# A change to a kernel

A Trainium2 kernel in Tile for eight cores. Each change is traced through the code before it is run; then its result is given, and at the end why.

## The inputs

From the reference program:

~~~python
D_MODEL = 2048
BATCH = 1
SEQ = 512
DEPTH = 1
EPS = 1e-6
D_MIX = 2 * D_MODEL
CONV_K = 4
CHUNK = 128
SSD_WIDTH = D_MIX // 2
SSD_HEAD_DIM = 64
SSD_HEADS = SSD_WIDTH // SSD_HEAD_DIM
SSD_GROUPS = 8
SSD_STATE = 128
SSD_XBC = SSD_WIDTH + 2 * SSD_GROUPS * SSD_STATE
LRU_WIDTH = D_MIX // 4
LRU_BLOCKS = 16
LRU_BLOCK = LRU_WIDTH // LRU_BLOCKS
LRU_C = 8.0
MLSTM_WIDTH = D_MIX // 4
MLSTM_HEADS = 4
MLSTM_HEAD_DIM = MLSTM_WIDTH // MLSTM_HEADS
MLSTM_QKV_BLOCK = 4
MLSTM_NBLK = MLSTM_WIDTH // MLSTM_QKV_BLOCK
MLSTM_KSCALE = MLSTM_HEAD_DIM ** -0.5
D_FF = ((8 * D_MODEL + 3 * 256 - 1) // (3 * 256)) * 256
IN_SIZES = (SSD_WIDTH, SSD_XBC, SSD_HEADS, LRU_WIDTH, LRU_WIDTH, MLSTM_WIDTH, MLSTM_WIDTH)
D_IN = sum(IN_SIZES)
IN_SPLITS = [sum(IN_SIZES[:i + 1]) for i in range(len(IN_SIZES) - 1)]
kernel_name = "hymba_ssd_rglru_mlstm_hybrid"
_first_inputs = setup_float32
_narrow_inputs = setup_float32
~~~

The reference program's inputs, by name, type and shape, before any split over the cores:

~~~text
x: bfloat16 [1, 512, 2048]
norm1_w: bfloat16 [1, 2048]
w_in: bfloat16 [1, 2048, 10272]
ssd_conv_w: bfloat16 [1, 4, 4096]
ssd_conv_b: bfloat16 [1, 4096]
ssd_dt_bias: bfloat16 [1, 32]
ssd_a_log: bfloat16 [1, 32]
ssd_d: bfloat16 [1, 32]
ssd_norm_w: bfloat16 [1, 2048]
lru_conv_w: bfloat16 [1, 4, 1024]
lru_conv_b: bfloat16 [1, 1024]
lru_w_a: bfloat16 [1, 16, 64, 64]
lru_b_a: bfloat16 [1, 1024]
lru_w_x: bfloat16 [1, 16, 64, 64]
lru_b_x: bfloat16 [1, 1024]
lru_lambda: bfloat16 [1, 1024]
ml_conv_w: bfloat16 [1, 4, 1024]
ml_conv_b: bfloat16 [1, 1024]
ml_w_q: bfloat16 [1, 256, 4, 4]
ml_w_k: bfloat16 [1, 256, 4, 4]
ml_w_v: bfloat16 [1, 256, 4, 4]
ml_w_if: bfloat16 [1, 3072, 8]
ml_b_if: bfloat16 [1, 8]
ml_norm_w: bfloat16 [1, 1024]
w_out: bfloat16 [1, 4096, 2048]
norm2_w: bfloat16 [1, 2048]
w_gate_up: bfloat16 [1, 2048, 11264]
w_down: bfloat16 [1, 5632, 2048]
norm_f_w: bfloat16 [2048]
~~~

## The kernel

This version passes the check below. Parts that the changes do not touch are left out, as marked.

~~~python
import numpy as np
from concourse import mybir
import concourse.bass as bass
BF = mybir.dt.bfloat16
F32 = mybir.dt.float32
AF = mybir.ActivationFunctionType
ALU = mybir.AluOpType
AX = mybir.AxisListType
ALL = [list(range(8))]
C8 = ("core_a", "core_b", "hbm")
EPS = 1e-6
def input_shard_spec():
# ... lines 13 to 30 left out
def kernel(tc, ins, outs):
    nc = tc.nc
    out = outs[0]
    V, S, G, T = nc.vector, nc.scalar, nc.gpsimd, nc.tensor
    I = {k: v for k, v in ins.items()}
# ... lines 36 to 43 left out
    mix = mes.enter_context(tc.tile_pool(name="mix", bufs=1))
    def ps():
        return pp.tile([128, 512], F32, name="ps", tag="ps")
    def psb():
        return pp.tile([128, 1024], BF, name="psb", tag="ps")
    def new(shape, dt, name, tag=None):
        return pool.tile(shape, dt, name=name, tag=tag or name)
    def mnew(shape, dt, name, tag=None, bufs=None):
        return mix.tile(shape, dt, name=name, tag=tag or name, bufs=bufs)
# ... lines 53 to 59 stand in the diff
        tc.add_manual_dep(dma.ins, ins.ins.name, mybir.DependencyInfo(mybir.DependencyClass.Sync, mybir.DependencyReason.DATA), reason="pace")
    ident = new([128, 128], BF, "ident")
    G.memset(ident[:], 1.0)
    G.affine_select(out=ident[:], in_=ident[:], pattern=[[1, 128]], compare_op=ALU.is_equal, fill=0.0, base=0, channel_multiplier=-1)
    onesb = new([128, 128], BF, "onesb")
    V.memset(onesb[:], 1.0)
    onesf = new([128, 128], F32, "onesf")
    V.memset(onesf[:], 1.0)
# ... lines 68 to 70 left out
    nstg = new([16, 128], BF, "nstg")
    S.dma_start(out=nstg[:], in_=I["norm1_w"][0].rearrange("(k p) -> k p", p=128))
    xr = new([128, 4, 2048], BF, "xr", tag="R32")
    xv = x.rearrange("(c p) d -> p c d", p=128)
    nc.sync.dma_start(out=xr[:, :, 0:512], in_=xv[:, :, 0:512])
    pid = nc.sync.partition_id()
    p1 = (pid // 2) * 2 + 1 - pid % 2
    wi1 = new([128, 16, 704], BF, "wi1", tag="BIG1")
    wil = new([128, 16, 128], BF, "wil")
    wiz = new([128, 16, 256], BF, "wiz", tag="BIG2")
    wig = new([128, 16, 256], BF, "wig", tag="BIG3")
    wdtp = new([128, 16, 4], BF, "wdtp")
    def ldw(dst, src, mul, n, ks=slice(0, 16)):
        return nc.sync.dma_start(out=dst, in_=w_in[:, ks, bass.ds(pid * mul + src, n)])
    def ldx(q):
        nc.sync.dma_start(out=xr[:, :, 512 * q:512 * q + 512], in_=xv[:, :, 512 * q:512 * q + 512])
    ldx(1)
    ldw(wi1[:, 0:8, 0:128], 8224, 128, 128, slice(0, 8))
    ldx(2)
# ... lines 90 to 96 stand in the diff
        D(out=stg[row:row + n, :], in_=src)
# ... lines 98 to 108 stand in the diff
    lds(51, 1, ssb[:, bass.ds(pid * 128 + 3072, 128)])
    lds(26, 4, ssc[:, bass.ds(pid * 256, 128)])
    lds(30, 4, ssc[:, bass.ds(pid * 256 + 128, 128)])
# ... lines 112 to 118 stand in the diff
    bif = I["ml_b_if"]
# ... lines 120 to 137 stand in the diff
    bdm = mnew([128, 32, 4], BF, "bdm")
    G.memset(bdm[:], 1.0)
    G.affine_select(out=bdm[:], in_=bdm[:], pattern=[[-4, 32], [0, 4]], compare_op=ALU.is_ge, fill=0.0, base=0, channel_multiplier=1)
    G.affine_select(out=bdm[:], in_=bdm[:], pattern=[[4, 32], [0, 4]], compare_op=ALU.is_ge, fill=0.0, base=3, channel_multiplier=-1)
    upf = new([128, 128], F32, "upf")
# ... lines 143 to 148 stand in the diff
            G.dma_start(out=dcolb[64 * hh:64 * hh + 64, j:j + 1],
                        in_=I["ssd_d"][0:1, 2 * j + hh:2 * j + hh + 1].broadcast_to([64, 1]))
    lwa = mnew([128, 128], BF, "lwa")
    lwx = mnew([128, 128], BF, "lwx")
    G.memset(lwa[:], 0.0)
    G.memset(lwx[:], 0.0)
# ... lines 155 to 160 stand in the diff
    wguv = I["w_gate_up"][0].rearrange("(r j p) n -> p j r n", j=2, p=128)
    def ldg(dst, j):
        ds_ = []
        for u in range(2):
            ds_.append(D(out=dst[:, :, 640 * u:640 * u + 640], in_=wguv[:, j, :, bass.ds(pid * 704 + 5632 * u, 640)]))
        for u in range(2):
            ds_.append(D(out=dst[:, :, 1280 + 64 * u:1344 + 64 * u], in_=wguv[:, j, :, bass.ds(pid * 704 + 5632 * u + 640, 64)]))
        return ds_
# ... lines 169 to 175 stand in the diff
        G.memset(hl[:], 0.0)
        V.tensor_copy(hb_[:, 0:n], src)
        V.tensor_copy(hl[:, 0:n], hb_[:, 0:n])
        V.tensor_tensor(hl[:, 32:32 + n], src, hl[:, 0:n], ALU.subtract)
        p = ps()
        T.transpose(p[0:64, 0:128], hl[:], identf[:])
        r = pool.tile([64, 128], BF, name="rows", tag="rows", bufs=1)
        V.tensor_copy(r[:], p[0:64, 0:128])
        return r
    def rowbc(src, dgt):
        V.tensor_tensor(dgt[:].rearrange("p (c t) -> p c t", c=4), identf[:].unsqueeze(1).broadcast_to([128, 4, 128]),
                        src.unsqueeze(2).broadcast_to([128, 4, 128]), ALU.mult)
        p = ps()
        T.matmul(p[:], onesf[:], dgt[:], start=True, stop=True)
        return p
    def rowbcb(src, dgt):
        for c in range(4):
            V.tensor_scalar(dgt[:, 128 * c:128 * c + 128], ident[:], src[:, c:c + 1], None, ALU.mult)
        p = ps()
        T.matmul(p[:], onesb[:], dgt[:], start=True, stop=True)
        return p
    xT = new([128, 16, 512], BF, "xT", tag="XT")
    ssq = new([128, 4, 4], F32, "ssq")
    PE, DV, AC = mybir.EngineType.PE, mybir.EngineType.DVE, mybir.EngineType.Activation
    rs = new([128, 4], F32, "rs")
    hbf = new([128, 16], F32, "hbf")
    aneg = new([128, 4], F32, "aneg")
    sp = new([128, 8], F32, "sp")
# ... lines 204 to 210 stand in the diff
    hq = mnew([128, 2, 128], BF, "hq")
    gw = mnew([128, 2, 16], BF, "gw")
    def mmk(acc, w, ks):
        for k in ks:
            T.matmul(acc[:], w[:, k, :], xT[:, k, :], start=(k == 0), stop=(k == 15))
    def diags(name, eng):
        for i in range(4):
# ... lines 218 to 274 stand in the diff
        p = ps()
        mmk(p, w, range(16))
        return p
    def vconv(src, wc, bc):
        acc = fslot("cacc")
        V.tensor_scalar(acc[:], src[:, 4:516], cols[:, wc + 3:wc + 4], cols[:, bc:bc + 1], ALU.mult, ALU.add)
        for kk in range(3):
            V.scalar_tensor_tensor(acc[:], src[:, 1 + kk:513 + kk], cols[:, wc + kk:wc + kk + 1], acc[:], ALU.mult, ALU.add)
        return acc
    def conv(src, name):
        p = ps()
        for kk in range(4):
            T.matmul(p[:], cw[:, cwi[name] + kk, :], src[:, 1 + kk:513 + kk], start=(kk == 0), stop=(kk == 3))
        return p
    def cumsum(src, n, name):
        p = ps()
        for c in range(4):
            for c2 in range(c + 1):
                T.matmul(p[:, n * c:n * c + n], upf[:] if c2 == c else onesf[:], src[:, c2, :],
                         start=(c2 == 0), stop=(c2 == c))
        t = new([128, 4 * n], F32, name)
        V.tensor_copy(t[:], p[:, 0:4 * n])
        return t
    bank = {0: (0, 0), 1: (1, 0), 3: (1, 384), 2: (2, 0)}
    off = {0: 0, 1: 512, 3: 896, 2: 1024}
    spans = [(0, 0, 512), (1, 512, 512), (2, 1024, 256)]
    def scores(lhs, rhs, nk):
        banks = [ps(), ps(), ps()]
        for j in range(4):
            b, o = bank[j]
            w = 512 - 128 * j
            for n in range(nk):
                T.matmul(banks[b][:, o:o + w], lhs(n)[:, 128 * j:128 * j + 128], rhs(n)[:, 128 * j:512], start=(n == 0), stop=(n == nk - 1))
        return banks
    def colsum(dst, src, last):
        for c in range(4):
# ... lines 311 to 317 stand in the diff
            n = cc.remote_dma_broadcast_einops(dst, src, remote_sem=sem, repeat=PAT)
            cc.wait_inc(sem, n, acquire=[dst])
# ... lines 320 to 358 stand in the diff
            T.matmul(pg[:, 16 * c:16 * c + 16], mx[:, 4 + 128 * c:132 + 128 * c], gw[:, 1, :], start=False, stop=True)
        gmine = mnew([128, 8, 8], F32, "gmine")
# ... lines 361 to 415 stand in the diff
            V.tensor_reduce(vs[:, n:n + 1], wq4[:, 3 * n + 2, :], AX.X, ALU.add)
# ... lines 417 to 471 stand in the diff
            for i in range(2):
                c = 2 * half + i
# ... lines 474 to 500 stand in the diff
            banks = [ps(), ps(), ps()]
            e = mnew([128, 1280], BF, "E", bufs=2)
            for j in (0, 1, 3, 2):
                b, o = bank[j]
                for c in range(j, 4):
                    v = banks[b][:, o + 128 * (c - j):o + 128 * (c - j) + 128]
                    T.matmul(v, sel[:, 4 * c + h, :], csrows[:], start=True, stop=(c > j))
# ... lines 508 to 511 left out
            V.tensor_tensor(prs[h][:], e[:], sc[:], ALU.mult)
        def headB(h):
            jt, hh = h // 2, h % 2
            if hh == 0:
                py[jt] = ps()
            y = py[jt][64 * hh:64 * hh + 64]
            for j in range(4):
# ... lines 519 to 531 stand in the diff
                T.matmul(pn[m][:, 128 * j:512], vv[:, j, 128 * m:128 * m + 128], prm[:, off[j]:off[j] + 512 - 128 * j], start=(j == 0), stop=(j == 3))
        pd = ps()
        for c in range(4):
            for j in range(c + 1):
                T.matmul(pd[:, c:c + 1], prm[:, off[j] + 128 * (c - j):off[j] + 128 * (c - j) + 128], onesb[:, 0:1], start=(j == 0), stop=(j == c))
        mst = new([128, 4, 4], F32, "mst")
        V.scalar_tensor_tensor(mst[:, 0, :], pd[:, 0:4], -1.0, en[:], ALU.mult, ALU.max)
        V.tensor_tensor(mst[:, 0, :], pd[:, 0:4], mst[:, 0, :], ALU.max)
        V.scalar_tensor_tensor(mst[:, 1, :], mst[:, 0, :], EPS, mst[:, 0, :], ALU.mult, ALU.mult)
        sqm = [bslot("sqm"), bslot("sqm")]
        for m in range(2):
# ... lines 543 to 550 stand in the diff
                T.matmul(pvv[:, 4 * m + c:4 * m + c + 1], sqm[m][:, 128 * c:128 * c + 128], onesb[:, 0:1], start=True, stop=True)
# ... lines 552 to 558 stand in the diff
        S.activation(lth[:], lt[0][:], AF.Tanh, scale=sp[:, 3:4], bias=sp[:, 3:4])
        la2 = fslot("la2")
# ... lines 561 to 621 stand in the diff
                if first:
                    T.matmul(ph[j][:], ident[:], xoT[:, j, :], start=True, stop=False)
# ... lines 624 to 632 stand in the diff
                T.matmul(pv[:, 4 * j + c:4 * j + c + 1], sqs[j][:, 128 * c:128 * c + 128], onesb[:, 0:1], start=True, stop=True)
        V.tensor_scalar(mst[:, 3, :], pv[:, 0:4], 1.0 / 256, EPS, ALU.mult, ALU.add)
        V.scalar_tensor_tensor(mst[:, 3, :], pv[:, 4:8], 1.0 / 256, mst[:, 3, :], ALU.mult, ALU.add)
        rpow(mst[:, 3, :])
        pyr = rowbcb(mst[:, 3, :], bslot("dgb"))
        for j in range(2):
# ... lines 639 to 647 stand in the diff
        return ffn.tile(shape, dt, name=name, tag=name, bufs=bufs)
    hwA = new([128, 8, 512], BF, "hwA", tag="XT")
    hwB = new([128, 8, 520], BF, "hwB", tag="MX")
    hT = new([128, 2, 512], BF, "hT")
    with tc.collective(replica_groups=ALL, shared_outs=[hwA[:], hwB[:]], sems=2) as cc:
        sems = cc.sems
        def ag(dst, src, sem):
            n = cc.remote_dma_broadcast_einops(dst, src, remote_sem=sem, repeat="R p f -> S p R f")
            cc.wait_inc(sem, n, acquire=[dst])
# ... lines 657 to 659 left out
        for j in range(2):
            V.tensor_scalar(hw[j][:, 0:512], ph[j][:], cols[:, 16 + j:17 + j], None, ALU.mult)
            if j == 0:
                ag(hwA[:], hw[0][:], sems[0])
# ... lines 664 to 669 left out
        ag(hwB[:], hw[1][:], sems[1])
# ... lines 671 to 678 left out
        after(nc.sync.dma_start(out=wd[:, 5 * r:5 * r + 5, :], in_=wdv[r, 0:640, :].rearrange("(j p) n -> p j n", p=128)), stred)
    after(nc.sync.dma_start(out=wdt, in_=wdv[:, 640:704, :].rearrange("r p n -> p r n")), stred)
# ... lines 681 to 685 left out
    def ag(cc, dst, src, sem):
        n = cc.remote_dma_broadcast_einops(dst, src, remote_sem=sem, repeat="R p f -> S p R f")
        cc.wait_inc(sem, n, acquire=[dst])
# ... lines 689 to 692 left out
    with tc.collective(replica_groups=ALL, shared_outs=[a[:] for a in acts] + [actt], sems=6) as cc:
        def finish_ff(f, pgt, pup):
# ... lines 695 to 703 left out
            ag(cc, acts[f][:] if f < 5 else actt[0:64], a[0:n], cc.sems[f])
        first = [(ps(), ps()) for _ in range(3)]
# ... lines 706 to 736 left out
    with tc.collective(replica_groups=ALL, shared_outs=[fin[:]], sems=4) as cc:
        for c in range(4):
# ... lines 739 to 750 left out
            ag(cc, fin[:, c], fo[:], cc.sems[c])
# ... lines 752 to 759 left out
~~~

## The check

Each version is built for the chip and then run in the instruction-level simulator with its race detector on. The run must end, and the outputs must be finite and agree with the reference within bounds. A version can fail by a data race, a semaphore race, a deadlock, NaN or inf, wrong values, a read of memory that it has not written, or a refusal by the build. The simulator fills memory that was never written with NaN and refuses most reads of bytes that still belong to an earlier tile. Tile gives a tile its slot at its first write; tiles of one tag take their slots in the order in which the code first writes them, while other ready work may be reordered; a deadlock over slots is found when the kernel is built.

## Change 1, to the kernel above

~~~diff
--- before.py
+++ after.py
@@ -53,7 +53,7 @@
     def t512(dt, name):
         return mix.tile([128, 512], F32, name=name, tag="f", bufs=8)
     def fslot(name):
-        return mix.tile([128, 512], F32, name=name, tag="f", bufs=9)
+        return mix.tile([128, 512], F32, name=name, tag="f", bufs=8)
     def bslot(name):
         return mix.tile([128, 512], BF, name=name, tag="b", bufs=6)
     def after(dma, ins):
@@ -90,7 +90,9 @@
     ldx(3)
     ldw(wi1[:, 8:16, 0:128], 8224, 128, 128, slice(8, 16))
     ldw(wdtp[:], 6144, 4, 4)
+    stg0 = new([8, 128], BF, "stg0")
     stg = new([64, 128], BF, "stg")
+    V.memset(stg[:], 0.0)
     mlc, ssc, mlb, ssb = I["ml_conv_w"][0], I["ssd_conv_w"][0], I["ml_conv_b"], I["ssd_conv_b"]
     D = nc.sync.dma_start
     def lds(row, n, src):
@@ -98,11 +100,15 @@
     wq4 = mnew([128, 6, 4], BF, "wq4")
     wif = mnew([128, 3, 8], BF, "wif")
     hb = new([128, 16], BF, "hb")
-    lds(18, 4, mlc[:, bass.ds(pid * 128, 128)])
-    lds(46, 1, mlb[:, bass.ds(pid * 128, 128)])
+    S.dma_start(out=hb[:, 0:4], in_=I["ssd_dt_bias"][0:1, :].broadcast_to([128, 4]))
+    S.dma_start(out=hb[:, 4:8], in_=I["ssd_a_log"][0:1, :].broadcast_to([128, 4]))
+    S.dma_start(out=stg0[5:6, :], in_=I["lru_lambda"][:, :])
+    D(out=stg0[0:4, :], in_=mlc[:, bass.ds(pid * 128, 128)])
+    D(out=stg0[4:5, :], in_=mlb[:, bass.ds(pid * 128, 128)])
     for n, nm in enumerate(["ml_w_q", "ml_w_k", "ml_w_v"]):
         D(out=wq4[:, n, :], in_=I[nm][0].rearrange("n c d -> (n c) d")[bass.ds(pid * 128, 128), :])
     D(out=wif[:], in_=I["ml_w_if"][0].rearrange("(n c) g -> c n g", n=3)[bass.ds(pid * 128, 128)])
+    ldw(wi1[:, :, 128:256], 4096, 128, 128)
     lds(34, 4, ssc[:, bass.ds(pid * 128 + 2048, 128)])
     lds(38, 4, ssc[:, bass.ds(pid * 128 + 3072, 128)])
     lds(50, 1, ssb[:, bass.ds(pid * 128 + 2048, 128)])
@@ -112,7 +118,13 @@
     lds(48, 2, ssb[:, bass.ds(pid * 256, 256)].rearrange("o (h c) -> (o h) c", h=2))
     lds(22, 4, mlc[:, bass.ds(p1 * 128, 128)])
     lds(47, 1, mlb[:, bass.ds(p1 * 128, 128)])
-    ldw(wi1[:, :, 128:256], 4096, 128, 128)
+    lds(16, 2, I["norm2_w"][0].rearrange("(k p) -> k p", p=128))
+    lds(42, 4, I["lru_conv_w"][0])
+    lds(52, 1, I["lru_conv_b"][:, :])
+    lds(53, 1, I["lru_b_a"][:, :])
+    lds(54, 1, I["lru_b_x"][:, :])
+    lds(56, 2, I["ssd_norm_w"][0].rearrange("(k p) -> k p", p=128))
+    lds(58, 1, I["ml_norm_w"][:, :])
     ldw(wi1[:, :, 256:384], 5120, 128, 128)
     for n, nm in enumerate(["ml_w_q", "ml_w_k", "ml_w_v"]):
         D(out=wq4[:, 3 + n, :], in_=I[nm][0].rearrange("n c d -> (n c) d")[bass.ds(p1 * 128, 128), :])
@@ -120,18 +132,8 @@
     ghead = pid // 2
     D(out=hb[:, 8:9], in_=bif[0:1, bass.ds(ghead, 1)].broadcast_to([128, 1]))
     D(out=hb[:, 9:10], in_=bif[0:1, bass.ds(ghead + 4, 1)].broadcast_to([128, 1]))
-    xo = mnew([128, 4, 256], BF, "xo", tag="xd")
+    xo = new([128, 4, 256], BF, "xo", tag="hT")
     D(out=xo[:], in_=xv[:, :, bass.ds(pid * 256, 256)])
-    S.dma_start(out=hb[:, 0:4], in_=I["ssd_dt_bias"][0:1, :].broadcast_to([128, 4]))
-    S.dma_start(out=hb[:, 4:8], in_=I["ssd_a_log"][0:1, :].broadcast_to([128, 4]))
-    S.dma_start(out=stg[16:18, :], in_=I["norm2_w"][0].rearrange("(k p) -> k p", p=128))
-    S.dma_start(out=stg[42:46, :], in_=I["lru_conv_w"][0])
-    S.dma_start(out=stg[52:53, :], in_=I["lru_conv_b"][:, :])
-    S.dma_start(out=stg[53:54, :], in_=I["lru_b_a"][:, :])
-    S.dma_start(out=stg[54:55, :], in_=I["lru_b_x"][:, :])
-    S.dma_start(out=stg[55:56, :], in_=I["lru_lambda"][:, :])
-    S.dma_start(out=stg[56:58, :], in_=I["ssd_norm_w"][0].rearrange("(k p) -> k p", p=128))
-    S.dma_start(out=stg[58:59, :], in_=I["ml_norm_w"][:, :])
     mneg = new([128, 128], BF, "mneg")
     G.memset(mneg[:], 0.0)
     G.affine_select(out=mneg[:], in_=mneg[:], pattern=[[1, 128]], compare_op=ALU.is_ge, fill=-1e30, base=0, channel_multiplier=-1)
@@ -143,6 +145,12 @@
     G.affine_select(out=upf[:], in_=onesf[:], pattern=[[1, 128]], compare_op=ALU.is_ge, fill=0.0, base=0, channel_multiplier=-1)
     mexp = new([128, 4], F32, "mexp")
     G.memset(mexp[:], -0.5)
+    sel = new([64, 16, 128], BF, "sel")
+    G.memset(sel[:], 1.0)
+    evs = {}
+    for nm in ("mx", "B", "C", "xs0", "xs1", "lx"):
+        evs[nm] = mnew([128, 516], BF, "ev" + nm)
+        G.memset(evs[nm][:, 0:4], 0.0)
     dcolb = new([128, 2], BF, "dcolb")
     for j in range(2):
         for hh in range(2):
@@ -155,6 +163,8 @@
     for b in range(2):
         G.dma_start(out=lwa[64 * b:64 * b + 64, 64 * b:64 * b + 64], in_=I["lru_w_a"][0, b])
         G.dma_start(out=lwx[64 * b:64 * b + 64, 64 * b:64 * b + 64], in_=I["lru_w_x"][0, b])
+    G.affine_select(out=sel[0:32], in_=sel[0:32], pattern=[[1, 16], [0, 128]], compare_op=ALU.is_equal, fill=0.0, base=0, channel_multiplier=-1)
+    G.affine_select(out=sel[32:64], in_=sel[32:64], pattern=[[1, 16], [0, 128]], compare_op=ALU.is_equal, fill=0.0, base=0, channel_multiplier=-1)
     wfb = new([128, 256], BF, "wfb")
     G.dma_start(out=wfb[:], in_=I["norm_f_w"].rearrange("(o n) -> o n", o=1).broadcast_to([128, 256]))
     wgA = new([128, 8, 1408], BF, "wgA")
@@ -169,7 +179,6 @@
     cols = new([128, 64], F32, "cols")
     hcols = new([128, 64], F32, "hcols")
     identf = new([128, 128], F32, "identf")
-    sel = new([64, 16, 128], BF, "sel")
     def hilo(src, n):
         hl = pool.tile([128, 64], F32, name="hl", tag="hl", bufs=1)
         hb_ = pool.tile([128, 16], BF, name="hib", tag="hib", bufs=1)
@@ -204,7 +213,7 @@
     rbc = mnew([128, 512], F32, "rbc")
     cw = mnew([128, 16, 128], BF, "cw")
     cwi = {"mx": 0, "mxp": 4, "B": 8, "C": 12}
-    cwc = {"mx": 18, "mxp": 22, "B": 34, "C": 38}
+    cwc = {"mx": 60, "mxp": 22, "B": 34, "C": 38}
     wbd = mnew([128, 6, 128], BF, "wbd")
     wife = mnew([128, 3, 8, 2], BF, "wife")
     wbt = mnew([128, 6, 128], BF, "wbt")
@@ -218,57 +227,57 @@
             eng.tensor_scalar(cw[:, cwi[name] + i, :], ident[:], cols[:, cwc[name] + i:cwc[name] + i + 1], None, ALU.mult)
     def mkbd(n):
         V.tensor_tensor(wbd[:, n, :].rearrange("p (a b) -> p a b", b=4), bdm[:], wq4[:, n, :].unsqueeze(1).broadcast_to([128, 32, 4]), ALU.mult)
-    with tc.manual_schedule(engines={PE, DV, AC}):
-        V.tensor_copy(identf[:], ident[:])
-        p = psb()
-        T.transpose(p[:, 0:16], nstg[:], ident[0:16, 0:16])
-        V.tensor_copy(cols[:, 0:16], p[:, 0:16])
-        pmx = ps()
-        for q in range(4):
-            for kk in range(4):
-                k = 4 * q + kk
-                p = psb()
-                for c in range(4):
-                    T.transpose(p[:, 128 * c:128 * c + 128], xr[:, c, 128 * k:128 * k + 128], ident[:])
-                if kk % 2 == 0:
-                    V.tensor_scalar(xT[:, k, :], p[:, 0:512], cols[:, k:k + 1], None, ALU.mult)
-                else:
-                    S.activation(xT[:, k, :], p[:, 0:512], AF.Copy, scale=cols[:, k:k + 1])
-            if q >= 1:
-                mmk(pmx, wi1[:, :, 0:128], range(4 * q - 4, 4 * q))
+    POOL = mybir.EngineType.Pool
+    es2 = ExitStack()
+    es2.enter_context(tc.manual_schedule(engines={PE, DV, AC, POOL}))
+    V.tensor_copy(identf[:], ident[:])
+    p = psb()
+    T.transpose(p[:, 0:16], nstg[:], ident[0:16, 0:16])
+    V.tensor_copy(cols[:, 0:16], p[:, 0:16])
+    pmx = ps()
+    def stats(q):
+        for c in range(4):
+            junk = bslot("junk")
+            if c < 2:
+                S.activation(junk[:], xr[:, c, 512 * q:512 * q + 512], AF.Square, accum_out=ssq[:, c, q:q + 1])
+            else:
+                V.scalar_tensor_tensor(junk[:], xr[:, c, 512 * q:512 * q + 512], 1.0, xr[:, c, 512 * q:512 * q + 512],
+                                       ALU.mult, ALU.mult, accum_out=ssq[:, c, q:q + 1])
+    for q in range(4):
+        if q == 3:
+            stats(q)
+            V.tensor_reduce(rs[:], ssq[:], AX.X, ALU.add)
+            V.tensor_scalar(rs[:], rs[:], 1.0 / 2048, EPS, ALU.mult, ALU.add)
+            G.tensor_tensor(rs[:], rs[:], mexp[:], ALU.pow)
+        for kk in range(4):
+            k = 4 * q + kk
+            p = psb()
             for c in range(4):
-                junk = bslot("junk")
-                if c < 2:
-                    S.activation(junk[:], xr[:, c, 512 * q:512 * q + 512], AF.Square, accum_out=ssq[:, c, q:q + 1])
-                else:
-                    V.scalar_tensor_tensor(junk[:], xr[:, c, 512 * q:512 * q + 512], 1.0, xr[:, c, 512 * q:512 * q + 512],
-                                           ALU.mult, ALU.mult, accum_out=ssq[:, c, q:q + 1])
-            if q == 1:
-                V.memset(sel[:], 1.0)
-                G.affine_select(out=sel[0:32], in_=sel[0:32], pattern=[[1, 16], [0, 128]], compare_op=ALU.is_equal, fill=0.0, base=0, channel_multiplier=-1)
-                G.affine_select(out=sel[32:64], in_=sel[32:64], pattern=[[1, 16], [0, 128]], compare_op=ALU.is_equal, fill=0.0, base=0, channel_multiplier=-1)
-        V.tensor_reduce(rs[:], ssq[:], AX.X, ALU.add)
-        V.tensor_scalar(rs[:], rs[:], 1.0 / 2048, EPS, ALU.mult, ALU.add)
-        G.tensor_tensor(rs[:], rs[:], mexp[:], ALU.pow)
-        V.tensor_copy(hbf[:, 0:8], hb[:, 0:8])
-        S.activation(aneg[:], hbf[:, 4:8], AF.Exp)
-        pst_ = psb()
-        T.transpose(pst_[:, 0:59], stg[0:59, :], ident[0:59, 0:59])
-        V.tensor_copy(cols[:, 16:59], pst_[:, 16:59])
-        S.activation(sp[:, 0:1], cols[:, 55:56], AF.Softplus, scale=-1.0)
-        mmk(pmx, wi1[:, :, 0:128], range(12, 16))
-        p = rowbcb(rs[:], bslot("dgb"))
-        V.tensor_copy(rbc[:], p[:])
-        mx = mnew([128, 516], BF, "mx")
-        G.memset(mx[:, 0:4], 0.0)
-        mxev = V.tensor_tensor(mx[:, 4:516], pmx[:], rbc[:], ALU.mult)
-        diags("mx", V)
+                T.transpose(p[:, 128 * c:128 * c + 128], xr[:, c, 128 * k:128 * k + 128], ident[:])
+            if kk % 2 == 0:
+                V.tensor_scalar(xT[:, k, :], p[:, 0:512], cols[:, k:k + 1], None, ALU.mult)
+            else:
+                S.activation(xT[:, k, :], p[:, 0:512], AF.Copy, scale=cols[:, k:k + 1])
+        if q >= 1:
+            mmk(pmx, wi1[:, :, 0:128], range(4 * q - 4, 4 * q))
+        if q < 3:
+            stats(q)
+    p = psb()
+    T.transpose(p[:, 0:6], stg0[0:6, :], ident[0:6, 0:6])
+    V.tensor_copy(cols[:, 60:64], p[:, 0:4])
+    V.tensor_copy(cols[:, 59:60], p[:, 4:5])
+    V.tensor_copy(cols[:, 55:56], p[:, 5:6])
+    diags("mx", V)
+    mmk(pmx, wi1[:, :, 0:128], range(12, 16))
+    prb = rowbcb(rs[:], bslot("dgb"))
+    S.activation(rbc[:], prb[:], AF.Copy)
+    mx = evs["mx"]
+    V.tensor_tensor(mx[:, 4:516], pmx[:], rbc[:], ALU.mult)
     yall = new([128, 4, 8, 512], BF, "yall", tag="R32")
     mxall = new([128, 8, 516], BF, "mxall", tag="MX")
     gall = new([128, 8, 8], F32, "gall")
-    def evict(p, name, tag="ev", bufs=3):
-        t = mnew([128, 516], BF, name, tag=tag, bufs=bufs)
-        G.memset(t[:, 0:4], 0.0)
+    def evict(p, nm):
+        t = evs[nm]
         V.tensor_tensor(t[:, 4:516], p[:], rbc[:], ALU.mult)
         return t
     def proj(w):
@@ -311,7 +320,7 @@
             T.matmul(dst[:, c:c + 1], src[:, 128 * c:128 * c + 128], onesb[:, 0:1], start=True, stop=True)
     def rpow(src):
         G.tensor_tensor(src, src, mexp[:], ALU.pow)
-    with tc.manual_schedule(engines={PE}), tc.collective(replica_groups=ALL, shared_outs=[mxall[:], gall[:], yall[:]], sems=6) as cc:
+    with tc.collective(replica_groups=ALL, shared_outs=[mxall[:], gall[:], yall[:]], sems=6) as cc:
         sems = cc.sems
         PAT = "R p f -> S p R f"
         def ag(dst, src, sem):
@@ -320,39 +329,25 @@
         mc = mnew([128, 2, 512], BF, "mc")
         ag(mxall[:], mx[:], sems[0])
         pcv = conv(mx, "mx")
-        silu = S.activation(mc[:, 0, :], pcv[:], AF.Silu, bias=cols[:, 46:47])
+        silu = S.activation(mc[:, 0, :], pcv[:], AF.Silu, bias=cols[:, 59:60])
         after(ldw(wi1[:, :, 384:640], 2048, 256, 256), silu)
-        V.tensor_scalar(hcols[:, 16:59], cols[:, 16:59], 0.5, None, ALU.mult)
-        V.tensor_scalar(sp[:, 2:3], sp[:, 0:1], -4.0, None, ALU.mult)
-        V.tensor_scalar(sp[:, 3:4], sp[:, 0:1], 4.0, None, ALU.mult)
-        pdt = ps()
-        for c in range(4):
-            for k in range(16):
-                T.matmul(pdt[:, 4 * c:4 * c + 4], xT[:, k, 128 * c:128 * c + 128], wdtp[:, k, :], start=(k == 0), stop=(k == 15))
         for n in range(3):
             mkbd(n)
         for g in range(2):
             V.tensor_copy(wife[:, :, :, g].rearrange("p n (h r) -> p n h r", r=2),
                           wif[:, :, 4 * g:4 * g + 4].unsqueeze(3).broadcast_to([128, 3, 4, 2]))
-        dtt = new([128, 4, 4], F32, "dtt")
-        V.tensor_tensor(dtt[:], pdt[:, 0:16].rearrange("p (c h) -> p c h", c=4), rs[:].unsqueeze(2).broadcast_to([128, 4, 4]), ALU.mult)
-        V.tensor_tensor(dtt[:], dtt[:], hbf[:, 0:4].unsqueeze(1).broadcast_to([128, 4, 4]), ALU.add)
-        dts = new([128, 4, 4], F32, "dts")
-        S.activation(dts[:], dtt[:], AF.Softplus)
-        da = new([128, 4, 4], F32, "da")
-        V.scalar_tensor_tensor(da[:], dts[:], -1.0, aneg[:].unsqueeze(1).broadcast_to([128, 4, 4]), ALU.mult, ALU.mult)
         p = psb()
         for n in range(3):
             T.transpose(p[:, 128 * n:128 * n + 128], wbd[:, n, :], ident[:])
         V.tensor_copy(wbt[:, 0:3, :].rearrange("p a b -> p (a b)"), p[:, 0:384])
         accB = ps()
-        mmk(accB, wi1[:, :, 128:256], range(0, 4))
+        mmk(accB, wi1[:, :, 128:256], range(0, 3))
         p = ps()
         for n in range(2):
             T.matmul(p[:, 0:16], wbt[:, n, :], wife[:, n].rearrange("p a b -> p (a b)"), start=(n == 0), stop=(n == 1))
         T.matmul(p[:, 16:32], wbt[:, 2, :], wife[:, 2].rearrange("p a b -> p (a b)"), start=True, stop=True)
         V.tensor_copy(gw[:].rearrange("p a b -> p (a b)"), p[:, 0:32])
-        mmk(accB, wi1[:, :, 128:256], range(4, 8))
+        mmk(accB, wi1[:, :, 128:256], range(3, 6))
         pg = ps()
         for c in range(4):
             T.matmul(pg[:, 16 * c:16 * c + 16], mc[:, 0, 128 * c:128 * c + 128], gw[:, 0, :], start=True, stop=False)
@@ -361,55 +356,113 @@
         V.tensor_copy(gmine[:].rearrange("p s (c g) -> p c s g", g=2), pg[:, 0:64].rearrange("p (c s g) -> p c s g", c=4, g=2))
         n = cc.remote_dma_broadcast_einops(gall[:], gmine[:], remote_sem=sems[1], rearrange="R p S f -> S p R f")
         cc.wait_inc(sems[1], n, acquire=[gall[:]])
-        mmk(accB, wi1[:, :, 128:256], range(8, 16))
-        eB = evict(accB, "eB")
+        mmk(accB, wi1[:, :, 128:256], range(6, 16))
+        pst_ = psb()
+        T.transpose(pst_[:, 0:59], stg[0:59, :], ident[0:59, 0:59])
+        V.tensor_copy(cols[:, 16:55], pst_[:, 16:55])
+        V.tensor_copy(cols[:, 56:59], pst_[:, 56:59])
+        V.tensor_scalar(hcols[:, 16:59], cols[:, 16:59], 0.5, None, ALU.mult)
+        V.tensor_copy(hbf[:, 0:8], hb[:, 0:8])
+        eB = evict(accB, "B")
         diags("B", V)
-        cs = cumsum(da, 4, "cs")
-        ncs = new([128, 16], F32, "ncs")
-        V.tensor_scalar(ncs[:], cs[:], -1.0, None, ALU.mult)
+        pdt = ps()
+        for c in range(4):
+            for k in range(16):
+                T.matmul(pdt[:, 4 * c:4 * c + 4], xT[:, k, 128 * c:128 * c + 128], wdtp[:, k, :], start=(k == 0), stop=(k == 15))
+        dtt = new([128, 4, 4], F32, "dtt")
+        V.tensor_tensor(dtt[:], pdt[:, 0:16].rearrange("p (c h) -> p c h", c=4), rs[:].unsqueeze(2).broadcast_to([128, 4, 4]), ALU.mult)
+        V.tensor_tensor(dtt[:], dtt[:], hbf[:, 0:4].unsqueeze(1).broadcast_to([128, 4, 4]), ALU.add)
+        diags("C", V)
+        diags("mxp", V)
         accC = ps()
-        mmk(accC, wi1[:, :, 256:384], range(0, 8))
-        csrows = hilo(cs[:], 16)
+        mmk(accC, wi1[:, :, 256:384], range(0, 4))
         bT = mnew([128, 512], BF, "bT")
         cT = mnew([128, 512], BF, "cT")
         xsT = mnew([128, 2, 512], BF, "xsT")
         S.activation(bT[:], conv(eB, "B")[:], AF.Silu, bias=cols[:, 50:51])
-        mmk(accC, wi1[:, :, 256:384], range(8, 16))
-        eC = evict(accC, "eC")
-        diags("C", V)
-        diags("mxp", V)
-        xoT = new([128, 2, 512], BF, "xoT")
-        for j in range(2):
-            p = psb()
-            for c in range(4):
-                T.transpose(p[:, 128 * c:128 * c + 128], xo[:, c, 128 * j:128 * j + 128], ident[:])
-            V.tensor_copy(xoT[:, j, :], p[:, 0:512])
+        dts = new([128, 4, 4], F32, "dts")
+        S.activation(dts[:], dtt[:], AF.Softplus)
+        S.activation(sp[:, 0:1], cols[:, 55:56], AF.Softplus, scale=-1.0)
+        V.tensor_scalar(sp[:, 2:3], sp[:, 0:1], -4.0, None, ALU.mult)
+        V.tensor_scalar(sp[:, 3:4], sp[:, 0:1], 4.0, None, ALU.mult)
+        mmk(accC, wi1[:, :, 256:384], range(4, 16))
         V.tensor_copy(hbf[:, 8:10], hb[:, 8:10])
         mxp = mnew([128, 516], BF, "mxp")
         nc.sync.dma_start(out=mxp[:], in_=mxall[:, bass.ds(p1, 1), :].rearrange("p a f -> p (a f)"))
         gs = new([128, 4, 2], F32, "gs")
         gred = V.tensor_reduce(gs[:].rearrange("p c g -> p (c g)"), gall[:].rearrange("p r f -> p f r"), AX.X, ALU.add)
         after(ldw(wil[:], 7200, 128, 128), gred)
+        after(ldw(wig[:, :, 128:256], 9248, 128, 128), gred)
         after(ldw(wig[:, :, 0:128], 6176, 128, 128), gred)
-        after(ldw(wig[:, :, 128:256], 9248, 128, 128), gred)
         after(ldw(wiz[:], 0, 256, 256), gred)
         for d in ldg(wgA, 0):
             after(d, gred)
         V.tensor_tensor(gs[:], gs[:], hbf[:, 8:10].unsqueeze(1).broadcast_to([128, 4, 2]), ALU.add)
         lf = new([128, 4, 1], F32, "lf")
         S.activation(lf[:], gs[:, :, 1:2], AF.Softplus, scale=-1.0)
+        S.activation(aneg[:], hbf[:, 4:8], AF.Exp)
+        eC = evict(accC, "C")
         accX = ps()
-        mmk(accX, wi1[:, :, 384:512], range(0, 8))
+        mmk(accX, wi1[:, :, 384:512], range(0, 6))
         S.activation(cT[:], conv(eC, "C")[:], AF.Silu, bias=cols[:, 51:52])
-        mmk(accX, wi1[:, :, 384:512], range(8, 16))
-        ex0 = evict(accX, "exs0")
-        S.activation(xsT[:, 0, :], vconv(ex0, 26, 48)[:], AF.Silu)
+        nb = cumsum(lf, 1, "nb")
+        am = new([128, 4], F32, "am")
+        V.tensor_tensor(am[:], gs[:, :, 0], nb[:], ALU.add)
+        abk = new([128, 4], F32, "abk")
+        V.tensor_scalar(abk[:], am[:], float(-np.log(16.0)), None, ALU.add)
+        da = new([128, 4, 4], F32, "da")
+        V.scalar_tensor_tensor(da[:], dts[:], -1.0, aneg[:].unsqueeze(1).broadcast_to([128, 4, 4]), ALU.mult, ALU.mult)
         for n in range(3, 6):
             mkbd(n)
+        S.activation(mc[:, 1, :], conv(mxp, "mxp")[:], AF.Silu, bias=cols[:, 47:48])
+        mmk(accX, wi1[:, :, 384:512], range(6, 11))
+        pa = rowbc(am[:], fslot("dg"))
+        mxm = mnew([128, 512], F32, "mxm")
+        V.tensor_tensor_scan(mxm[:], pa[:], onesb[:, 0:1].broadcast_to([128, 512]), 0.0, ALU.max, ALU.bypass)
+        mmk(accX, wi1[:, :, 384:512], range(11, 16))
+        ex0 = evict(accX, "xs0")
+        vc0 = vconv(ex0, 26, 48)
+        S.activation(xsT[:, 0, :], vc0[:], AF.Silu)
+        cs = cumsum(da, 4, "cs")
+        ncs = new([128, 16], F32, "ncs")
+        V.tensor_scalar(ncs[:], cs[:], -1.0, None, ALU.mult)
         p = psb()
         for n in range(2):
             T.transpose(p[:, 128 * n:128 * n + 128], wbd[:, 3 + n, :], ident[:])
         V.tensor_copy(wbt[:, 3:5, :].rearrange("p a b -> p (a b)"), p[:, 0:256])
+        accX = ps()
+        mmk(accX, wi1[:, :, 512:640], range(0, 4))
+        p = ps()
+        for n in range(2):
+            T.matmul(p[:, 128 * n:128 * n + 128], wbt[:, 3 * n, :], wbt[:, 3 * n + 1, :], start=True, stop=True)
+        V.tensor_copy(hq[:].rearrange("p a b -> p (a b)"), p[:, 0:256])
+        csrows = hilo(cs[:], 16)
+        mmk(accX, wi1[:, :, 512:640], range(4, 16))
+        ex1 = evict(accX, "xs1")
+        wgB = new([128, 8, 1408], BF, "wgB", tag="BIG1")
+        ldg(wgB, 1)
+        vc1 = vconv(ex1, 30, 49)
+        S.activation(xsT[:, 1, :], vc1[:], AF.Silu)
+        sc = mnew([128, 1280], BF, "sc")
+        bk = scores(lambda n: bT, lambda n: cT, 1)
+        for b, o, w in spans:
+            S.activation(sc[:, o:o + w], bk[b][:, 0:w], AF.Copy)
+        pmt = ps()
+        for c in range(4):
+            T.matmul(pmt[:, c:c + 1], mxm[0:1, 128 * c:128 * c + 128], onesf[0:1, 0:1], start=True, stop=True)
+        uT = mnew([128, 2, 512], BF, "uT")
+        for n in range(2):
+            p = ps()
+            T.matmul(p[:], hq[:, n, :], mc[:, n, :], start=True, stop=True)
+            S.activation(uT[:, n, :], p[:], AF.Copy)
+        en = new([128, 4], F32, "en")
+        V.tensor_tensor(en[:], nb[:], pmt[:, 0:4], ALU.subtract)
+        V.tensor_scalar(en[:], en[:], 41.0, None, ALU.min)
+        cd = fslot("cd")
+        V.tensor_tensor(cd[:].rearrange("p (c t) -> p c t", c=4), mxm[:].rearrange("p (c t) -> p c t", c=4),
+                        mneg[:].unsqueeze(1).broadcast_to([128, 4, 128]), ALU.subtract)
+        plx = ps()
+        mmk(plx, wil, range(0, 8))
         wvc = mnew([128, 2, 256], BF, "wvc")
         vs = mnew([128, 2], F32, "vs")
         for n in range(2):
@@ -417,55 +470,6 @@
             V.tensor_scalar(vs[:, n:n + 1], vs[:, n:n + 1], -1.0 / 256, None, ALU.mult)
             V.tensor_scalar(wvc[:, n, 128 * n:128 * n + 128], wbd[:, 3 * n + 2, :], vs[:, n:n + 1], None, ALU.add)
             V.tensor_scalar(wvc[:, n, 128 - 128 * n:256 - 128 * n], onesb[:], vs[:, n:n + 1], None, ALU.mult)
-        accX = ps()
-        mmk(accX, wi1[:, :, 512:640], range(0, 8))
-        p = ps()
-        for n in range(2):
-            T.matmul(p[:, 128 * n:128 * n + 128], wbt[:, 3 * n, :], wbt[:, 3 * n + 1, :], start=True, stop=True)
-        V.tensor_copy(hq[:].rearrange("p a b -> p (a b)"), p[:, 0:256])
-        nb = cumsum(lf, 1, "nb")
-        am = new([128, 4], F32, "am")
-        V.tensor_tensor(am[:], gs[:, :, 0], nb[:], ALU.add)
-        mmk(accX, wi1[:, :, 512:640], range(8, 16))
-        ex1 = evict(accX, "exs1")
-        wgB = new([128, 8, 1408], BF, "wgB", tag="BIG1")
-        ldg(wgB, 1)
-        S.activation(mc[:, 1, :], conv(mxp, "mxp")[:], AF.Silu, bias=cols[:, 47:48])
-        S.activation(xsT[:, 1, :], vconv(ex1, 30, 49)[:], AF.Silu)
-        pa = rowbc(am[:], fslot("dg"))
-        mxm = mnew([128, 512], F32, "mxm")
-        V.tensor_tensor_scan(mxm[:], pa[:], onesb[:, 0:1].broadcast_to([128, 512]), 0.0, ALU.max, ALU.bypass)
-        abk = new([128, 4], F32, "abk")
-        V.tensor_scalar(abk[:], am[:], float(-np.log(16.0)), None, ALU.add)
-        sc = mnew([128, 1280], BF, "sc")
-        bk = scores(lambda n: bT, lambda n: cT, 1)
-        for b, o, w in spans:
-            S.activation(sc[:, o:o + w], bk[b][:, 0:w], AF.Copy)
-        plx = proj(wil)
-        lx = evict(plx, "elx")
-        lxb = bslot("lxb")
-        lc = vconv(lx, 42, 52)
-        V.tensor_copy(lxb[:], lc[:])
-        pmt = ps()
-        for c in range(4):
-            T.matmul(pmt[:, c:c + 1], mxm[0:1, 128 * c:128 * c + 128], onesf[0:1, 0:1], start=True, stop=True)
-        en = new([128, 4], F32, "en")
-        V.tensor_tensor(en[:], nb[:], pmt[:, 0:4], ALU.subtract)
-        V.tensor_scalar(en[:], en[:], 41.0, None, ALU.min)
-        S.activation(en[:], en[:], AF.Exp)
-        em = mnew([128, 1280], BF, "E", bufs=2)
-        cd = fslot("cd")
-        V.tensor_tensor(cd[:].rearrange("p (c t) -> p c t", c=4), mxm[:].rearrange("p (c t) -> p c t", c=4),
-                        mneg[:].unsqueeze(1).broadcast_to([128, 4, 128]), ALU.subtract)
-        for j in range(4):
-            S.activation(em[:, off[j]:off[j] + 128], cd[:, 128 * j:128 * j + 128], AF.Exp, scale=-1.0, bias=abk[:, j:j + 1])
-            if j < 3:
-                S.activation(em[:, off[j] + 128:off[j] + 512 - 128 * j], mxm[:, 128 * j + 128:512], AF.Exp, scale=-1.0, bias=abk[:, j:j + 1])
-        uT = mnew([128, 2, 512], BF, "uT")
-        for n in range(2):
-            p = ps()
-            T.matmul(p[:], hq[:, n, :], mc[:, n, :], start=True, stop=True)
-            S.activation(uT[:, n, :], p[:], AF.Copy)
         vv = mnew([128, 4, 256], BF, "vv")
         for half in range(2):
             p = ps()
@@ -474,27 +478,28 @@
                 T.matmul(p[:, 256 * i:256 * i + 256], mx[:, 4 + 128 * c:132 + 128 * c], wvc[:, 0, :], start=True, stop=False)
                 T.matmul(p[:, 256 * i:256 * i + 256], mxp[:, 4 + 128 * c:132 + 128 * c], wvc[:, 1, :], start=False, stop=True)
             V.tensor_copy(vv[:, 2 * half:2 * half + 2, :].rearrange("p c e -> p (c e)"), p[:])
+        S.activation(en[:], en[:], AF.Exp)
+        em = mnew([128, 1280], BF, "E", bufs=2)
+        for j in range(4):
+            S.activation(em[:, off[j]:off[j] + 128], cd[:, 128 * j:128 * j + 128], AF.Exp, scale=-1.0, bias=abk[:, j:j + 1])
+            if j < 3:
+                S.activation(em[:, off[j] + 128:off[j] + 512 - 128 * j], mxm[:, 128 * j + 128:512], AF.Exp, scale=-1.0, bias=abk[:, j:j + 1])
+        mmk(plx, wil, range(8, 16))
+        lx = evict(plx, "lx")
         p = psb()
         for c in range(4):
             for j in range(2):
                 T.transpose(p[:, 256 * c + 128 * j:256 * c + 128 * j + 128], xsT[:, j, 128 * c:128 * c + 128], ident[:])
-        xd = mnew([128, 16, 64], BF, "xd", tag="xd")
-        V.tensor_tensor(xd[:], p[:].rearrange("p (g e) -> p g e", e=64),
-                        dts[:].rearrange("p c h -> p (c h)").unsqueeze(2).broadcast_to([128, 16, 64]), ALU.mult)
-        dcol = new([128, 2], F32, "dcol")
-        V.tensor_copy(dcol[:], dcolb[:])
-        dd = mnew([128, 2, 128], BF, "dd")
-        for j in range(2):
-            V.tensor_scalar(dd[:, j, :], ident[:], dcol[:, j:j + 1], None, ALU.mult)
-        po = proj(wig[:, :, 128:256])
-        ot = fslot("zt")
-        V.tensor_tensor(ot[:], po[:], rbc[:], ALU.mult)
-        tho = mnew([128, 512], BF, "tho")
-        S.activation(tho[:], ot[:], AF.Tanh, scale=0.5)
         prm = mnew([128, 1280], BF, "P", bufs=2)
         bk = scores(lambda n: mc[:, n, :], lambda n: uT[:, n, :], 2)
         for b, o, w in spans:
             V.tensor_tensor(prm[:, o:o + w], bk[b][:, 0:w], em[:, o:o + w], ALU.mult)
+        lxb = bslot("lxb")
+        lc = vconv(lx, 42, 52)
+        V.tensor_copy(lxb[:], lc[:])
+        xd = mnew([128, 16, 64], BF, "xd2")
+        V.tensor_tensor(xd[:], p[:].rearrange("p (g e) -> p g e", e=64),
+                        dts[:].rearrange("p c h -> p (c h)").unsqueeze(2).broadcast_to([128, 16, 64]), ALU.mult)
         py = [None, None]
         prs = [None] * 4
         def headA(h):
@@ -519,13 +524,11 @@
                 T.matmul(y[:, 128 * j:512], xd[:, 4 * j + h, :], prs[h][:, off[j]:off[j] + 512 - 128 * j], start=(j == 0), stop=False)
             T.matmul(y[:, :], dd[:, jt, 64 * hh:64 * hh + 64], xsT[:, jt, :], start=False, stop=True)
         headA(0)
-        lt = []
-        for (w, b) in ((lwa, 53), (lwx, 54)):
-            p = ps()
-            T.matmul(p[:], w[:], lxb[:], start=True, stop=True)
-            t = fslot("lt%d" % b)
-            S.activation(t[:], p[:], AF.Tanh, scale=0.5, bias=hcols[:, b:b + 1])
-            lt.append(t)
+        dcol = new([128, 2], F32, "dcol")
+        V.tensor_copy(dcol[:], dcolb[:])
+        dd = mnew([128, 2, 128], BF, "dd")
+        for j in range(2):
+            V.tensor_scalar(dd[:, j, :], ident[:], dcol[:, j:j + 1], None, ALU.mult)
         pn = [ps(), ps()]
         for m in range(2):
             for j in range(4):
@@ -543,8 +546,18 @@
             S.activation(sqm[m][:], pn[m][:], AF.Square)
         nsb = mnew([128, 512], F32, "nsb")
         S.activation(nsb[:], pn[0][:], AF.Copy, scale=hcols[:, 58:59])
-        pga = proj(wig[:, :, 0:128])
+        lt = []
+        for (w, b) in ((lwa, 53), (lwx, 54)):
+            p = ps()
+            T.matmul(p[:], w[:], lxb[:], start=True, stop=True)
+            t = fslot("lt%d" % b)
+            S.activation(t[:], p[:], AF.Tanh, scale=0.5, bias=hcols[:, b:b + 1])
+            lt.append(t)
+        po = proj(wig[:, :, 128:256])
+        ot = fslot("zt")
+        V.tensor_tensor(ot[:], po[:], rbc[:], ALU.mult)
         headB(0)
+        headA(1)
         pvv = ps()
         for m in range(2):
             for c in range(4):
@@ -552,7 +565,8 @@
         V.scalar_tensor_tensor(mst[:, 2, :], pvv[:, 0:4], 1.0 / 256, mst[:, 1, :], ALU.mult, ALU.add)
         V.scalar_tensor_tensor(mst[:, 2, :], pvv[:, 4:8], 1.0 / 256, mst[:, 2, :], ALU.mult, ALU.add)
         rpow(mst[:, 2, :])
-        headA(1)
+        tho = mnew([128, 512], BF, "tho")
+        S.activation(tho[:], ot[:], AF.Tanh, scale=0.5)
         la = fslot("la")
         S.activation(la[:], lt[0][:], AF.Exp, scale=sp[:, 2:3], bias=sp[:, 2:3])
         lth = fslot("lth")
@@ -561,61 +575,66 @@
         S.activation(la2[:], la[:], AF.Square)
         V.scalar_tensor_tensor(la2[:], la2[:], 1.0, lth[:], ALU.add, ALU.mult)
         V.tensor_scalar(la2[:], la2[:], 1e-18, None, ALU.max)
-        S.activation(la2[:], la2[:], AF.Ln)
-        S.activation(la2[:], la2[:], AF.Exp, scale=0.5)
         V.scalar_tensor_tensor(lth[:], lt[1][:], 1.0, lxb[:], ALU.add, ALU.mult)
-        V.scalar_tensor_tensor(la2[:], la2[:], 0.5, lth[:], ALU.mult, ALU.mult)
-        lh = fslot("lh")
-        V.tensor_tensor_scan(lh[:], la[:], la2[:], 0.0, ALU.mult, ALU.add)
+        pga = proj(wig[:, :, 0:128])
+        pmr = rowbcb(mst[:, 2, :], bslot("dgb"))
+        t1 = fslot("t1")
+        V.scalar_tensor_tensor(t1[:], tho[:], 1.0, pmr[:], ALU.add, ALU.mult)
+        yml = bslot("yml")
+        V.tensor_tensor(yml[:], nsb[:], t1[:], ALU.mult)
+        ag(yall[:, 1], yml[:], sems[3])
         lg = fslot("lg")
         V.tensor_tensor(lg[:], pga[:], rbc[:], ALU.mult)
+        woL = new([128, 16, 256], BF, "woL", tag="BIG3")
+        wov = I["w_out"][0]
+        nc.sync.dma_start(out=woL[:], in_=wov[2048:4096, :].rearrange("(k p) n -> p k n", p=128))
         lg2 = fslot("lg2")
         V.tensor_tensor(lg2[:], lg[:], lg[:], ALU.mult)
         V.tensor_scalar(lg2[:], lg2[:], 0.044715, 1.0, ALU.mult, ALU.add)
         V.tensor_tensor(lg2[:], lg2[:], lg[:], ALU.mult)
-        S.activation(lg2[:], lg2[:], AF.Tanh, scale=0.7978845608028654)
-        V.scalar_tensor_tensor(lg2[:], lg2[:], 1.0, lg[:], ALU.add, ALU.mult)
-        ylru = bslot("ylru")
-        V.scalar_tensor_tensor(ylru[:], lh[:], 0.5, lg2[:], ALU.mult, ALU.mult)
-        ag(yall[:, 0], ylru[:], sems[2])
-        woL = new([128, 16, 256], BF, "woL", tag="BIG3")
-        wov = I["w_out"][0]
-        nc.sync.dma_start(out=woL[:], in_=wov[2048:4096, :].rearrange("(k p) n -> p k n", p=128))
         sz = mnew([128, 2, 512], BF, "sz")
+        zts = []
         def gate(j, pz):
             zt = fslot("zt")
             V.tensor_tensor(zt[:], pz[:], rbc[:], ALU.mult)
             th = fslot("th")
             S.activation(th[:], zt[:], AF.Tanh, scale=0.5)
             V.scalar_tensor_tensor(sz[:, j, :], th[:], 1.0, zt[:], ALU.add, ALU.mult)
-        pz = ps()
-        mmk(pz, wiz[:, :, 0:128], range(0, 8))
-        pmr = rowbcb(mst[:, 2, :], bslot("dgb"))
-        t1 = fslot("t1")
-        V.scalar_tensor_tensor(t1[:], tho[:], 1.0, pmr[:], ALU.add, ALU.mult)
-        yml = bslot("yml")
-        V.tensor_tensor(yml[:], nsb[:], t1[:], ALU.mult)
-        ag(yall[:, 1], yml[:], sems[3])
-        mmk(pz, wiz[:, :, 0:128], range(8, 16))
-        gate(0, pz)
         headB(1)
         headA(2)
-        pz = ps()
-        mmk(pz, wiz[:, :, 128:256], range(0, 12))
+        S.activation(lg2[:], lg2[:], AF.Tanh, scale=0.7978845608028654)
+        V.scalar_tensor_tensor(lg2[:], lg2[:], 1.0, lg[:], ALU.add, ALU.mult)
+        gate(0, proj(wiz[:, :, 0:128]))
         headB(2)
         headA(3)
-        mmk(pz, wiz[:, :, 128:256], range(12, 16))
-        gate(1, pz)
-        woS = new([128, 16, 256], BF, "woS", tag="BIG2")
-        wos = wov[0:2048, :].rearrange("(r j p) n -> p j r n", j=2, p=128)
-        for j in range(2):
-            nc.sync.dma_start(out=woS[:, 8 * j:8 * j + 8, :], in_=wos[:, j])
+        S.activation(la2[:], la2[:], AF.Ln)
+        S.activation(la2[:], la2[:], AF.Exp, scale=0.5)
+        V.scalar_tensor_tensor(la2[:], la2[:], 0.5, lth[:], ALU.mult, ALU.mult)
+        lh = fslot("lh")
+        V.tensor_tensor_scan(lh[:], la[:], la2[:], 0.0, ALU.mult, ALU.add)
+        ylru = bslot("ylru")
+        V.scalar_tensor_tensor(ylru[:], lh[:], 0.5, lg2[:], ALU.mult, ALU.mult)
+        ag(yall[:, 0], ylru[:], sems[2])
         yg = [fslot("yg0"), fslot("yg1")]
         sqs = [bslot("sqs"), bslot("sqs")]
         def ssd_out(j):
             V.scalar_tensor_tensor(yg[j][:], py[j][:], 0.5, sz[:, j, :], ALU.mult, ALU.mult)
             S.activation(sqs[j][:], yg[j][:], AF.Square)
         ssd_out(0)
+        pz1 = proj(wiz[:, :, 128:256])
+        headB(3)
+        gate(1, pz1)
+        ssd_out(1)
+        woS = new([128, 16, 256], BF, "woS", tag="BIG2")
+        wos = wov[0:2048, :].rearrange("(r j p) n -> p j r n", j=2, p=128)
+        for j in range(2):
+            nc.sync.dma_start(out=woS[:, 8 * j:8 * j + 8, :], in_=wos[:, j])
+        xoT = new([128, 2, 512], BF, "xoT")
+        for j in range(2):
+            p = psb()
+            for c in range(4):
+                T.transpose(p[:, 128 * c:128 * c + 128], xo[:, c, 128 * j:128 * j + 128], ident[:])
+            S.activation(xoT[:, j, :], p[:, 0:512], AF.Copy)
         ph = [ps(), ps()]
         def oproj(kind, first=False, last=False):
             for j in range(2):
@@ -624,9 +643,7 @@
                 for r in range(8):
                     w = (woL if kind < 2 else woS)[:, 8 * (kind % 2) + r, 128 * j:128 * j + 128]
                     T.matmul(ph[j][:], w, yall[:, kind, r, :], start=False, stop=(last and r == 7))
-        headB(3)
-        ssd_out(1)
-        oproj(0, first=True)
+        oproj(1, first=True)
         pv = ps()
         for j in range(2):
             for c in range(4):
@@ -639,9 +656,10 @@
             yssd = bslot("yssd")
             V.scalar_tensor_tensor(yssd[:], yg[j][:], cols[:, 56 + j:57 + j], pyr[:], ALU.mult, ALU.mult)
             ag(yall[:, 2 + j], yssd[:], sems[4 + j])
-        oproj(1)
+        oproj(0)
         oproj(2)
         oproj(3, last=True)
+    es2.close()
     mes.close()
     ffn = es.enter_context(tc.tile_pool(name="ffn", bufs=1, reuse_waits="tile"))
     def fnew(shape, dt, name, bufs=1):
~~~

### Trace

1. Hunks in order.
 - `fslot`: tag "f", 9 to 8 slots.
 - `stg0` [8,128] is new; `stg` gets `V.memset`; staging DMAs move, and rows 18-21, 46 and 55 of `stg` move to `stg0`.
 - `xo` goes from mix tag "xd" to pool tag "hT".
 - `sel` is built on GpSimd; six `evs` tiles are preallocated.
 - `cwc["mx"]` becomes 60.
 - Startup: the manual region covers PE, DVE, ACT and Pool and stays open until `es2.close()`; rstd comes before the last transposes.
 - `evict` uses `evs`; the mLSTM, LRU and SSD work is reordered; `xd` has tag "xd2"; `oproj` order is 1, 0, 2, 3.

2. Columns. Does every column read have a writer? `stg0[0:4]` is `mlc`, `stg0[4:5]` is `mlb`, `stg0[5:6]` is `lru_lambda`, so the transpose of `stg0[0:6, :]` reads six written rows. Copies give cols 60:64, 59 and 55. The reads `cols[:, 60+i]`, bias `59:60` and Softplus on `55:56` match. `stg` rows 16-17, 22-45, 47-54 and 56-58 come from `lds`; rows 18-21, 46 and 55, plus 0-15, hold the memset zero, so `stg[0:59]` has no unwritten byte. The copies 16:55 and 56:59 skip 55. `hcols` reads 16:59, all written by then. Closed.

3. Does a DMA into `stg` race with the memset? The memset stands before `lds` and both name the tile, so Tile orders the overlapping writes. The six `stg0` rows come from ACT and SP DMAs on disjoint rows.

4. Statistics. The loop runs q=0: transposes, `stats(0)`; q=1: transposes, `mmk` 0..3, `stats(1)`; q=3: `stats(3)` first, then `tensor_reduce`. All four q columns of `ssq` are written before the reduce. `mmk(pmx...)` covers 0..3, 4..7, 8..11 in the loop and 12..15 after; start falls only on k=0, stop on k=15. `pmx` has its own bank. `rbc` is now an ACT copy from PSUM, and the `mx` multiply has one PSUM input. Legal.

5. `evs`. Each tile is 516 columns: G writes 0:4 and `evict` or the `mx` multiply writes 4:516. The convolutions read from 1, `ag` sends 0:516. Every name passed ("B", "C", "xs0", "xs1", "lx") is in the tuple. `sel` is memset to 1 on Pool, then two selects cover partitions 0:32 and 32:64; the only printed reader is `headA`, far later.

6. Four manual engines: does any program-order queue wait for something later in its own order? Producers against readers: `dts` before `da`, `aneg` before `da`, `da` before `cumsum`, `csrows` before `headA`; `mkbd(3..5)` before `wbt` 3:5, then `hq`, then `uT`; `mc[:, 1]` before `uT`; `abk` and `cd` before `em`; `wvc` before `vv`; `dd` before `headB(0)`; `sp` 2:4 before `la`; `mst` 0:2 before `pvv`; `tho` before `t1`; `lg2` and `lh` before `ylru`; `xoT` before `oproj(1, first=True)`. Code order is thus one valid serial order for the printed lines, and four engines each following it cannot form a dependency cycle.

7. Slots of "f" with eight. First writes: dg, cacc0, cacc1, cd, lc, lt53, lt54, ot, la, lth, la2, t1, lg, lg2, zt0, th0, lh, yg0, zt1, th1, yg1. Live at `la2`: lt53, lt54, la, lth, la2, five. After the `lth` combination lt54 is dead; at `lg2`: la, lth, la2, lg, lg2 and perhaps t1, six. At gate 0: la, lth, la2, lg2, zt0, th0, with lg finished. At `lh`: la, la2, lg2, lh, as lth's last read stands just before. Never above eight.

8. Would a strict rotation differ? `lh` is the 17th, and the 9th is `la`, which the scan writing `lh` reads; a strict rotation by eight would block there. Tile takes slots from a free pool, and at `lh` the slots of t1, zt0, th0 and lg are free, so no wait on `la` is forced.

9. PSUM tag "ps"; its slot count is in left-out lines, and the Trainium skill's PSUM page gives eight banks. Widest printed points: `plx` while `vv` runs is 2; transposes `p` with three score banks is 4, `p` being read by `xd` before `headA(0)`; `py[0]` with `headA(2)` is 4; `py[0]`, `py[1]` and `headA(3)` is 5; ph, pv and pyr is 4; `first` is 6. Fits eight.

10. "b" with six: at the tail yml, ylru, sqs0, sqs1, dgb, yssd. The second `yssd` is a seventh tile, but dgb ends at the matmul of `rowbcb` before either `yssd`, and the yml and ylru sends also drain. "E" holds em and e0, em ending at `prm`. "P" holds prm and prs0; prs1 in `headA(1)` follows the last reads of prm (`pd`) and of prs0 (`headB(0)`). Later heads alternate likewise.

11. Reused storage. `hT` takes `xo`'s 2048 bytes; `xo`'s last read is the transpose for `xoT`, before any `hT` write. `woL` (BIG3) stands after `pga`, the last `wig` read; `woS` (BIG2) after `pz1`, the last `wiz` read; `wgB` (BIG1) after the last `wi1` read.

12. Space per partition. Dropped: f 2048, three ev tiles and mx 4 x 1032 = 4128, tag xd 2048. Added: six evs 6192, xd2 2048, stg0 256. Net +272; with 32-byte padding 6 x 1056 - 4 x 1056 - 2048 + 256 = +320. Printed tiles: pool large tags 32768+22528+8192+8192+22528+16384+8320 = 118912, with wil, sel, xoT, hT 12288 and small ones near 5.8 KB; mix near 74.5 KB. About 211.6 KB against about 212,800 bytes usable. Tight, and tiles in left-out lines cannot be counted, so a small risk of refusal stays.

13. Collectives. Sends come in the order mx, gmine, yml, ylru, yssd0, yssd1 on every core, and no send depends on receiving a later one: gmine needs only local data, yml needs `mxall` and `gall`, `yssd` follows `oproj(1)`, which needs yml from all. Semaphores 0, 1, 3, 2, 4, 5 are each used once. Even if Pool waits in this order, all cores reach each send. `woL` row blocks 8*(kind%2) still pair with `yall[:, kind]`; start is in the identity matmul, last in kind 3.

14. The riskiest item is the eight-slot "f" tag around `lh` under four ordered engines, closed by the `la2` product that ends `lth` and the earlier ends of ot, t1, lg and zt0. Remaining doubt is the tight SBUF total and unseen lines. No failure follows from the printed lines; a pass is forecast.

Verdict before the run: it passes the check (chance of passing: 77 in 100).

### Result

The version passed the check.

## Why change 1 passed

A near version produced NaN or inf:

~~~text
concourse.bass_interp.WorkerFailure: Worker process crashed during simulation: 1 (exit code 1), 2 (exit code 1), 3 (exit code 1), 4 (exit code 1), 5 (exit code 1), 6 (exit code 1), 7 (exit code 1), 8 (exit code 1)
Worker 1 raised bass_rust.NonfiniteError: psb_463 has 640 nan elements, 12.82051282051282%
(The other workers' errors are in this exception's `raised`, and on stderr.)
~~~

From that version to this one:

~~~diff
--- before.py
+++ after.py
@@ -93,4 +93,5 @@
     stg0 = new([8, 128], BF, "stg0")
     stg = new([64, 128], BF, "stg")
+    V.memset(stg[:], 0.0)
     mlc, ssc, mlb, ssb = I["ml_conv_w"][0], I["ssd_conv_w"][0], I["ml_conv_b"], I["ssd_conv_b"]
     D = nc.sync.dma_start
~~~

The place most likely to break is `stg`. The change moves three writes, six rows (18-21, 46, 55), to `stg0`, yet `T.transpose(pst_[:, 0:59], stg[0:59, :], ident[0:59, 0:59])` still reads them. `V.memset(stg[:], 0.0)`, placed before every `lds`, gives those rows zeros.

The near version lacks only that line. Its `psb_463` has 640 NaN, 12.82051 percent, so 4992 elements were checked: 128 × 39, the shape of `pst_[:, 16:55]`. 640 is 128 × 5: columns 18-21 and 46. The stopping read is therefore likely `V.tensor_copy(cols[:, 16:55], pst_[:, 16:55])`; the message names only the tile. Column 55 lies outside both copies.

The rule, from the stated check and the message: never-written memory holds NaN, and the run stopped at a read of 39 PSUM columns that carried it, not at the transpose that read the unwritten rows. In the kernel before the change rows 0-15 of `stg` were also unwritten, and its transpose read them without stopping the run; its copy took only 16:59, all written by `lds` and the ACT DMAs.

The real values reach `cols` 60:64, 59 and 55 through `stg0[0:6, :]`, whose six rows are all written. No printed line uses `cols` or `hcols` 18-21 or 46 for a result, so on a chip the missing memset would likely feed only unused columns (not run).

The trace in hindsight. The forecast was right. Step 2 decided it: it listed the abandoned `stg` rows and closed them with the memset zeros, the line the near version lacks.

Step 7's list recounts correctly: it includes `lc`, the `cacc` of `vconv(lx, 42, 52)`, before lt53, so `lh` is 17th and `la` 9th, as step 8 says. Its live counts stay within eight; the five at `la2` is an upper count, since lt53 has its last read in the `lth` activation just before.

Step 9 rested on the left-out bank count, step 10 on the left-out allocation of `prs`, step 12 on estimated totals (its net +272 and +320 recount correctly). The pass settles that space, slots and banks suffice in the build.

To carry over. When staged rows move to another tile but a transpose still spans the old rows, check that every column later copied out has a writer for its source row, even columns whose values nothing uses.
